# A change to a kernel

A Trainium2 kernel in Tile for eight cores. Each change is traced through the code before it is run; then its result is given, and at the end why.

## The inputs

From the reference program:

~~~python
D_MODEL = 1024
BATCH = 1
SEQ = 256
DEPTH = 2
N_A_LAYERS = DEPTH // 2
N_B_LAYERS = DEPTH - N_A_LAYERS
HG_HEADS = 8
HG_DK = D_MODEL // HG_HEADS
HG_DV = D_MODEL // HG_HEADS
HG_KEY = HG_HEADS * HG_DK
HG_VAL = HG_HEADS * HG_DV
HG_CHUNK = 64
ATT_HEADS = 8
ATT_HD = D_MODEL // ATT_HEADS
ATT_SCALE = ATT_HD ** -0.5
MOBA_BLOCK = 256
MOBA_TOPK = 3
Q_CHUNK = 16
NUM_BUCKETS = 32
MAX_DISTANCE = 1024
N_GROUPS = 4
EXPERTS_PER_GROUP = 8
N_EXPERTS = N_GROUPS * EXPERTS_PER_GROUP
EXPERT_TOPK = 2
EXPERT_FF = D_MODEL // 2
ROW_BLOCK = 128
EPS = 1e-6
kernel_name = 'hgrn2_moba_yoco_hmoe'
_drawn_inputs = setup_float32
def setup_float32(seed: int = 0) -> dict:
    key = jax.random.key(0)
    ks = jax.random.split(key, 24)
    def nrm(k, shape, scale):
        return jax.random.normal(k, shape, jnp.float32) * scale
    res = (2.0 * DEPTH) ** -0.5
    return {
        'x': nrm(ks[0], (BATCH, SEQ, D_MODEL), 1.0),
        'mix_norm': 1.0 + nrm(ks[1], (DEPTH, D_MODEL), 0.05),
        'ffn_norm': 1.0 + nrm(ks[2], (DEPTH, D_MODEL), 0.05),
        'hg_w_in': nrm(ks[3], (N_A_LAYERS, D_MODEL, 2 * HG_KEY + 2 * HG_VAL), D_MODEL ** -0.5),
        'hg_lb': nrm(ks[4], (N_A_LAYERS + 1, HG_KEY), 0.5),
        'hg_o_norm': 1.0 + nrm(ks[5], (N_A_LAYERS, HG_DV), 0.05),
        'hg_w_out': nrm(ks[6], (N_A_LAYERS, HG_VAL, D_MODEL), HG_VAL ** -0.5 * res),
        'kv_norm': 1.0 + nrm(ks[7], (D_MODEL,), 0.05),
        'w_kv': nrm(ks[8], (D_MODEL, 2 * ATT_HEADS * ATT_HD), D_MODEL ** -0.5),
        'k_norm': 1.0 + nrm(ks[9], (ATT_HD,), 0.05),
        'att_w_q': nrm(ks[10], (N_B_LAYERS, D_MODEL, ATT_HEADS * ATT_HD), D_MODEL ** -0.5),
        'q_norm': 1.0 + nrm(ks[11], (N_B_LAYERS, ATT_HD), 0.05),
        'att_w_o': nrm(ks[12], (N_B_LAYERS, ATT_HEADS * ATT_HD, D_MODEL), (ATT_HEADS * ATT_HD) ** -0.5 * res),
        'rel_bias': nrm(ks[13], (NUM_BUCKETS, ATT_HEADS), 0.5),
        'moe_w_group': nrm(ks[14], (DEPTH, D_MODEL, N_GROUPS), D_MODEL ** -0.5),
        'moe_b_group': nrm(ks[15], (DEPTH, N_GROUPS), 0.01),
        'moe_w_expert': nrm(ks[16], (DEPTH, D_MODEL, N_EXPERTS), D_MODEL ** -0.5),
        'moe_b_expert': nrm(ks[17], (DEPTH, N_EXPERTS), 0.01),
        'moe_w_in': nrm(ks[18], (DEPTH, N_EXPERTS, D_MODEL, 2 * EXPERT_FF), D_MODEL ** -0.5),
        'moe_w_out': nrm(ks[19], (DEPTH, N_EXPERTS, EXPERT_FF, D_MODEL), EXPERT_FF ** -0.5 * res),
    }
def setup_float32(seed=0):
    import zlib
    import numpy as np
    out = dict(_drawn_inputs(seed))
    spreads = {}
    factors = {'kv_norm': 4.582,
     'k_norm': 8.0,
     'q_norm': 5.829,
     'moe_b_group': 6.703,
     'moe_b_expert': 5.332}
    for name, (base, spread) in spreads.items():
        noise = np.random.default_rng([zlib.crc32(name.encode()), seed]).standard_normal(out[name].shape)
        drawn = base * np.exp(spread * noise) if base else spread * noise
        out[name] = __import__('jax').numpy.asarray(drawn.astype(out[name].dtype))
    for name, factor in factors.items():
        out[name] = (out[name] * factor).astype(out[name].dtype)
    return out
def setup_inputs():
    return {k: jnp.asarray(v).astype(jnp.bfloat16) for k, v in setup_float32(0).items()}
~~~

## The kernel

This version passes the check below.

~~~python
import numpy as np
import ml_dtypes
import concourse.bass as bass
from concourse import mybir
BF = mybir.dt.bfloat16
F32 = mybir.dt.float32
FR = mybir.dt.float32r
F16 = mybir.dt.float16
ALL = ("core_a", "core_b", "hbm")
RG = [list(range(8))]
AF = mybir.ActivationFunctionType
ALU = mybir.AluOpType
AX = mybir.AxisListType
EPS = 1e-6
FMIN = 0.004
BSTART = [0, 1, 2, 3, 4, 5, 6, 7, 8, 9, 10, 11, 12, 13, 14, 15, 16, 21, 27, 35, 46, 59, 77, 99, 128, 166, 216]
def input_shard_spec():
    return {
        "hg_lb": (None, ALL),
        "hg_w_out": (None, ALL, None),
        "att_w_q": (None, None, ALL),
        "att_w_o": (None, ALL, None),
        "rel_bias": (None, ALL),
        "moe_w_in": (None, ALL, None, None),
        "moe_w_out": (None, ALL, None, None),
    }
def _consts():
    p = np.arange(128)
    parts = {}
    parts["ident"] = np.eye(128)
    parts["anti"] = np.eye(128)[::-1]
    parts["ustrict"] = (p[:, None] < p[None, :]).astype(float)
    t = np.arange(256)
    m0 = (t[None, :] >= p[:, None]).astype(float)
    parts["cmask"] = m0
    i16 = np.arange(16)
    nm = np.where(i16[None, :] <= i16[:, None], 0.0, -30000.0).reshape(1, 256)
    parts["dmask"] = np.repeat(nm, 128, 0)
    parts["iota"] = np.repeat(np.arange(64)[None], 128, 0)
    parts["sel"] = (p[:, None] % 16 == np.arange(32)[None, :]).astype(float)
    off, pos = 0, {}
    for k, v in parts.items():
        pos[k] = (off, v.shape[1])
        off += v.shape[1]
    return np.concatenate(list(parts.values()), 1).astype(ml_dtypes.bfloat16), pos
def _bias_onehot():
    o = np.zeros((33, 384), np.float32)
    for i in range(384):
        d = 255 - i
        if d < 0:
            o[32, i] = -1e30
        else:
            b = max(k for k in range(27) if BSTART[k] <= d)
            o[b, i] = 1.0
    return o.astype(ml_dtypes.bfloat16)
def kernel(tc, ins, outs):
    nc = tc.nc
    V, S, G, T, SP = nc.vector, nc.scalar, nc.gpsimd, nc.tensor, nc.sync
    cnp, cpos = _consts()
    cdram = nc.inline_tensor(cnp, name="cst")
    ohdram = nc.inline_tensor(_bias_onehot(), name="boh")
    out = outs[0]
    pid = nc.sync.partition_id()
    from contextlib import ExitStack
    with ExitStack() as es:
        cp = es.enter_context(tc.sbuf_pool(name="cp", bufs=1))
        wp = es.enter_context(tc.sbuf_pool(name="wp", bufs=1))
        sb = es.enter_context(tc.sbuf_pool(name="sb", bufs=1))
        dr = es.enter_context(tc.tile_pool(name="dr", bufs=1, space=bass.MemoryType.DRAM))
        pp = es.enter_context(tc.psum_pool(name="pp", bufs=8))
        def psf(name):
            return pp.tile([128, 512], F32, name=name, tag="ps")
        def psb(name):
            return pp.tile([128, 1024], BF, name=name, tag="ps")
        def act6():
            i = mybir.InstLoadActFuncSet(name=nc.get_next_instruction_name(), act_func_set_id=6, engine=mybir.EngineType.Activation)
            return S.add_instruction(i)
        def after(x, y):
            tc.add_manual_dep(x.ins, y.ins.name, mybir.DependencyInfo(mybir.DependencyClass.Sync, mybir.DependencyReason.DATA), reason="order")
        ncst = cnp.shape[1]
        cst = cp.tile([128, ncst], BF, name="cst")
        xa = sb.tile([128, 2, 1024], BF, name="xa", tag="part")
        xsrc = ins["x"][0].rearrange("(a p) d -> p a d", a=2)
        SP.dma_start(out=xa[:, 0], in_=xsrc[:, 0])
        SP.dma_start(out=xa[:, 1], in_=xsrc[:, 1])
        SP.dma_start(out=cst[:, 0:128], in_=cdram[:, 0:128])
        nv = sb.tile([45, 128], BF, name="nv")
        SP.dma_start(out=nv[0:16], in_=ins["mix_norm"].rearrange("l (j p) -> (l j) p", p=128))
        SP.dma_start(out=nv[16:32], in_=ins["ffn_norm"].rearrange("l (j p) -> (l j) p", p=128))
        SP.dma_start(out=nv[32:40], in_=ins["kv_norm"].rearrange("(j p) -> j p", p=128))
        SP.dma_start(out=nv[40:42], in_=ins["hg_lb"][:, :])
        SP.dma_start(out=nv[42:43], in_=ins["hg_o_norm"][:, :])
        SP.dma_start(out=nv[43:44], in_=ins["q_norm"][:, :])
        SP.dma_start(out=nv[44:45], in_=ins["k_norm"].rearrange("(l c) -> l c", l=1))
        win = sb.tile([128, 8, 4, 128], BF, name="win", tag="win")
        wsrc = ins["hg_w_in"][0].rearrange("(j p) (s c) -> p j s c", j=8, s=4)
        for s_ in (1, 3, 0, 2):
            SP.dma_start(out=win[:, :, s_], in_=wsrc[:, :, s_, bass.ds(pid * 128, 128)])
        SP.dma_start(out=cst[:, 128:], in_=cdram[:, 128:])
        mset = {}
        for name, val in (("o1024", 1.0 / 1024), ("o128", 1.0 / 128), ("ones", 1.0)):
            mset[name] = cp.tile([128, 128], BF, name=name)
            G.memset(mset[name][:], val)
        def C(name, n=None):
            if name in mset:
                return mset[name][:, 0:n or 128]
            o, w = cpos[name]
            return cst[:, o:o + (n or w)]
        with nc.allow_non_contiguous_dma(reason="small vectors"):
            xo = sb.tile([32, 1024], BF, name="xo", tag="u2k")
            for a in range(2):
                SP.dma_start(out=xo[a * 16:(a + 1) * 16], in_=ins["x"][0, bass.ds(pid * 16 + a * 128, 16), :])
            wrb, rb = [], []
            for l in range(2):
                t = cp.tile([128, 8, 36], BF, name=f"wrb{l}")
                SP.dma_start(out=t[:, :, 0:4], in_=ins["moe_w_group"][l].rearrange("(j p) e -> p j e", j=8))
                SP.dma_start(out=t[:, :, 4:36], in_=ins["moe_w_expert"][l].rearrange("(j p) e -> p j e", j=8))
                wrb.append(t)
                t = cp.tile([32, 36], BF, name=f"rb{l}")
                SP.dma_start(out=t[:, 0:4], in_=ins["moe_b_group"][l:l + 1].to_broadcast([32, 4]))
                SP.dma_start(out=t[:, 4:36], in_=ins["moe_b_expert"][l:l + 1].to_broadcast([32, 32]))
                rb.append(t)
            relb = cp.tile([33, 1], BF, name="relb")
            G.memset(relb[:], 1.0)
            SP.dma_start(out=relb[0:32], in_=ins["rel_bias"][:, :])
            boh = cp.tile([33, 384], BF, name="boh")
            SP.dma_start(out=boh[:], in_=ohdram[:, :])
            vr = psf("vr")
            T.matmul(vr[0:1, 0:384], relb[:], boh[:], start=True, stop=True)
            vrow = sb.tile([1, 384], BF, name="vrow")
            V.tensor_copy(vrow[:], vr[0:1, 0:384])
            vd = dr.tile([1, 384], BF, name="vd")
            S.dma_start(out=vd[:], in_=vrow[:])
            H = cp.tile([128, 2, 256], BF, name="H")
            for a in range(2):
                vap = vd[0:1, 0:256]
                S.dma_start(out=H[:, a, 0:128 * (a + 1)], in_=bass.AP(vap.tensor, vap.offset + 128 - 128 * a, [[1, 128], [1, 128 * (a + 1)]]))
        wi, wo = {}, {}
        NSLOT = 16
        WINDOW = 4
        flight = []
        def stream(dst, src):
            d = SP.dma_start(out=dst, in_=src)
            if len(flight) >= WINDOW:
                tc.add_manual_dep(d.ins, flight[-WINDOW].ins.name,
                                  mybir.DependencyInfo(mybir.DependencyClass.Sync, mybir.DependencyReason.DATA),
                                  reason="bounded stream")
            flight.append(d)
        def wchunk(i, name):
            return wp.tile([128, 4, 1024], BF, name=name, tag=f"w{i % NSLOT}")
        def load_expert(l, e):
            i = (l * 4 + e) * 3
            src = ins["moe_w_in"][l, e].rearrange("(j p) f -> p j f", j=8)
            halves = []
            for c in range(2):
                t = wchunk(i + c, f"wi{l}{e}{c}")
                for h in range(4):
                    stream(t[:, h], src[:, 4 * c + h])
                halves.append(t)
            b = wchunk(i + 2, f"wo{l}{e}")
            src = ins["moe_w_out"][l, e].rearrange("(f p) d -> p f d", p=128)
            for h in range(4):
                stream(b[:, h], src[:, h])
            wi[l, e], wo[l, e] = halves, b
        who = cp.tile([128, 1024], BF, name="who")
        stream(who[:], ins["hg_w_out"][0])
        wao = cp.tile([128, 1024], BF, name="wao")
        for e in range(4):
            load_expert(0, e)
        ld6 = act6()
        nvp = psb("nvp")
        T.transpose(nvp[:, 0:45], nv[:], C("ident", 45)[0:45])
        nvT = cp.tile([128, 45], F32, name="nvT")
        V.tensor_copy(nvT[:], nvp[:, 0:45])
        ffn = [nvT[:, 16 + 8 * l:24 + 8 * l] for l in range(2)]
        mxn, kvn = nvT[:, 8:16], nvT[:, 32:40]
        lbd = cp.tile([128, 4], F32, name="lbd")
        V.tensor_tensor(lbd[:, 0:1], nvT[:, 41:42], nvT[:, 40:41], ALU.subtract)
        S.activation(lbd[:, 1:2], lbd[:, 0:1], AF.Exp)
        lbr = cp.tile([128, 4], F32, name="lbr")
        V.tensor_scalar(lbd[:, 2:3], lbd[:, 1:2], 1.0, None, ALU.add)
        V.reciprocal(lbr[:, 3:4], lbd[:, 2:3])
        V.tensor_scalar(lbr[:, 0:1], lbr[:, 3:4], FMIN, None, ALU.max)
        V.tensor_scalar(lbr[:, 1:2], lbr[:, 3:4], -1.0, 1.0, ALU.mult, ALU.add)
        vec = nvT[:, 42:45]
        G.tensor_scalar(nvT[:, 43:44], nvT[:, 43:44], float(128.0 ** -0.5), None, ALU.mult)
        wr = []
        for l in range(2):
            t = cp.tile([128, 8, 36], F32, name=f"wr{l}")
            G.tensor_tensor(t[:], wrb[l][:], ffn[l].unsqueeze(2).to_broadcast([128, 8, 36]), ALU.mult)
            wr.append(t)
        onesf = cp.tile([128, 1], F32, name="onesf")
        G.memset(onesf[:], 1.0)
        epst = cp.tile([128, 1], F32, name="epst")
        G.memset(epst[:], EPS)
        def rsqrt(dst, src, tmp, scale=1.0):
            S.activation(tmp, src, AF.Ln, bias=epst[0:tmp.shape[0]], scale=scale)
            S.activation(dst, tmp, AF.Exp, scale=-0.5)
        ss = sb.tile([128, 2], F32, name="ss")
        junk = sb.tile([128, 1024], BF, name="junk", tag="hrow")
        hT0 = sb.tile([128, 8, 256], F16, name="hT0", tag="b4c")
        idh = cp.tile([128, 128], F16, name="idh")
        G.tensor_copy(idh[:], C("ident"))
        for a in range(2):
            S.activation(junk[:], xa[:, a], AF.Square, accum_out=ss[:, a:a + 1])
        rs0 = sb.tile([128, 2], F32, name="rs0")
        xn = sb.tile([128, 2, 1024], F16, name="xn", tag="b4b")
        rr = sb.tile([128, 2], F32, name="rr")
        for a in range(2):
            rsqrt(rr[:, a:a + 1], ss[:, a:a + 1], rs0[:, a:a + 1], 1.0 / 1024)
            V.tensor_scalar(xn[:, a], xa[:, a], rr[:, a:a + 1], None, ALU.mult)
            pt = pp.tile([128, 1024], F16, name=f"xt{a}", tag="ps")
            ptv = pt[:].rearrange("p (j t) -> p j t", j=8)
            for j in range(8):
                T.transpose(ptv[:, j], xn[:, a, j * 128:(j + 1) * 128], idh[:])
            V.tensor_tensor(hT0[:, :, a * 128:(a + 1) * 128], ptv, nvT[:, 0:8].unsqueeze(2).to_broadcast([128, 8, 128]), ALU.mult)
        fg = psf("fg")
        qv = psf("qv")
        for dst, s_ in ((fg[:, 0:256], 1), (fg[:, 256:512], 3), (qv[:, 0:256], 0)):
            for j in range(8):
                T.matmul(dst, win[:, j, s_], hT0[:, j], start=j == 0, stop=j == 7)
        for a in range(2):
            for j in range(8):
                T.matmul(qv[:, 256 + a * 128:384 + a * 128], hT0[:, j, a * 128:(a + 1) * 128], win[:, j, 2], start=j == 0, stop=j == 7)
        xres = cp.tile([128, 8, 32], F32, name="xres0", tag="xr0")
        pt = psb("xot")
        ptv = pt[:, 0:256].rearrange("p (j t) -> p j t", j=8)
        for j in range(8):
            T.transpose(ptv[:, j], xo[:, j * 128:(j + 1) * 128], C("ident", 32)[0:32])
        V.tensor_copy(xres[:], ptv)
        kD = sb.tile([128, 16, 256], FR, name="kD", tag="win")
        G.memset(kD[:, 0:4, 64:128].bitcast(F32), 0.0)
        G.memset(kD[:, 8:12, 192:256].bitcast(F32), 0.0)
        ef = sb.tile([128, 2, 256], F32, name="ef", tag="e2k")
        u = sb.tile([128, 2, 256], F32, name="u", tag="u2k")
        lf = sb.tile([128, 256], F32, name="lf", tag="t1a")
        kk = sb.tile([128, 256], F32, name="kk", tag="t1b")
        fgv = fg[:].rearrange("p (s t) -> p s t", s=2)
        for i in range(2):
            S.activation(ef[:, i], fgv[:, i], AF.Exp, scale=-1.0)
            V.tensor_scalar(ef[:, i], ef[:, i], 1e30, None, ALU.min)
            S.activation(u[:, i], ef[:, i], AF.Ln, bias=1.0)
            if i == 0:
                S.activation(lf[:], ef[:, 0], AF.Ln, bias=1.0, scale=lbr[:, 0:1])
                V.tensor_tensor(lf[:], lf[:], u[:, 0], ALU.subtract)
            S.activation(u[:, i], u[:, i], AF.Exp, scale=-1.0)
        V.tensor_scalar(kk[:], u[:, 0], -1.0, 1.0, ALU.mult, ALU.add)
        V.tensor_scalar(kk[:], kk[:], lbr[:, 1:2], None, ALU.mult)
        bb = sb.tile([128, 16, 16], F32, name="bb")
        V.tensor_tensor_scan(bb[:].rearrange("p i r -> p (i r)"), onesf[:].to_broadcast([128, 256]), lf[:], 0.0, ALU.mult, ALU.add)
        bl = sb.tile([128, 16, 16], F32, name="bl", tag="t1a")
        V.tensor_tensor(bl[:], bb[:], bb[:, :, 7:8].to_broadcast([128, 16, 16]), ALU.subtract)
        pv = sb.tile([128, 16], F32, name="pv")
        G.tensor_copy(pv[:], bb[:, :, 7])
        dd = sb.tile([128, 16, 16], F32, name="dd", tag="dd")
        G.tensor_tensor(dd[:], pv[:].unsqueeze(2).to_broadcast([128, 16, 16]), pv[:].unsqueeze(1).to_broadcast([128, 16, 16]), ALU.subtract)
        G.tensor_tensor(dd[:], dd[:], C("dmask").rearrange("p (i r) -> p i r", i=16), ALU.add)
        eqk = sb.tile([128, 2, 256], F32, name="eqk", tag="e2k")
        D = sb.tile([128, 16, 16], F32, name="D", tag="D")
        blf = bl[:].rearrange("p i r -> p (i r)")
        S.activation(eqk[:, 0], blf, AF.Exp, scale=-1.0)
        S.activation(eqk[:, 1], blf, AF.Exp)
        S.activation(D[:], dd[:], AF.Exp)
        V.tensor_tensor(kk[:], kk[:], eqk[:, 0], ALU.mult)
        kl = kk[:].rearrange("p (i r) -> p i r", r=16)
        qs = sb.tile([128, 256], FR, name="qs", tag="xo")
        V.scalar_tensor_tensor(qs[:], qv[:, 0:256], float(128.0 ** -0.5), eqk[:, 1], ALU.mult, ALU.mult)
        vv = sb.tile([128, 256], FR, name="vv", tag="vv")
        S.copy(vv[:], qv[:, 256:512])
        gon = sb.tile([128, 256], F32, name="gon", tag="gon")
        V.scalar_tensor_tensor(gon[:], fg[:, 256:512], vec[:, 0:1], u[:, 1], ALU.mult, ALU.mult)
        kDv = kD[:].rearrange("p i (j r) -> p i j r", r=16)
        for g, eng in ((0, V), (1, G), (2, G), (3, V)):
            nJ = 4 * (g + 1)
            eng.tensor_tensor(
                kDv[:, 4 * g:4 * g + 4, 0:nJ],
                kl[:, 0:nJ].unsqueeze(1).to_broadcast([128, 4, nJ, 16]),
                D[:, 4 * g:4 * g + 4, 0:nJ].unsqueeze(3).to_broadcast([128, 4, nJ, 16]),
                ALU.mult)
        sc = psf("sc")
        for I in range(16):
            T.matmul(sc[:, 16 * I:16 * I + 16], kD[:, I, 0:128], qs[:, 16 * I:16 * I + 16], start=True, stop=True)
            if I >= 8:
                T.matmul(sc[:, 128 + 16 * I:144 + 16 * I], kD[:, I, 128:256], qs[:, 16 * I:16 * I + 16], start=True, stop=True)
        sT = sb.tile([128, 384], FR, name="sT")
        V.tensor_tensor(sT[:, 0:256], sc[:, 0:256], C("cmask"), ALU.mult)
        V.tensor_tensor(sT[:, 256:384], sc[:, 256:384], C("cmask", 128), ALU.mult)
        oT = psf("oT")
        T.matmul(oT[:, 0:256], vv[:, 0:128], sT[:, 0:256], start=True, stop=False)
        T.matmul(oT[:, 128:256], vv[:, 128:256], sT[:, 256:384], start=False, stop=True)
        osq = sb.tile([128, 256], BF, name="osq", tag="osq")
        S.activation(osq[:], oT[:, 0:256], AF.Square)
        om = psf("om")
        T.matmul(om[:, 0:256], C("o128"), osq[:], start=True, stop=True)
        orr = sb.tile([128, 256], F32, name="orr", tag="t1a")
        rsqrt(orr[:], om[:, 0:256], orr[:])
        ogf = sb.tile([128, 256], F32, name="ogf", tag="t1b")
        V.tensor_tensor(ogf[:], oT[:, 0:256], gon[:], ALU.mult)
        og = sb.tile([128, 256], F16, name="og", tag="og")
        V.tensor_tensor(og[:], ogf[:], orr[:], ALU.mult)
        def project_out(ogT, w, part):
            for a in range(2):
                for h in range(2):
                    ps = psf(f"po{a}{h}")
                    T.matmul(ps[:], ogT[:, a * 128:(a + 1) * 128], w[:, h * 512:(h + 1) * 512], start=True, stop=True)
                    if h == 0:
                        S.copy(part[:, a, 0:512], ps[:])
                    else:
                        V.tensor_copy(part[:, a, 512:1024], ps[:])
        def a2a_sum(part, xold, tag):
            rcv = sb.tile([128, 2, 1024], F16, name=f"rcv{tag}", tag="b4b")
            with tc.collective(replica_groups=RG, shared_outs=[rcv[:]], sems=1) as cc:
                (recv,) = cc.sems
                inc = cc.remote_dma_broadcast_einops(rcv[:], part[:], remote_sem=recv, rearrange="R (S q) a c -> S (R q) a c")
                cc.wait_inc(recv, inc, acquire=[rcv[:]])
            ps = psf(f"as{tag}")
            psv = ps[:, 0:256].rearrange("p (j t) -> p j t", j=8)
            for j in range(8):
                for a in range(2):
                    T.matmul(psv[:, j, a * 16:(a + 1) * 16], rcv[:, a, j * 128:(j + 1) * 128], C("sel", 16), start=True, stop=True)
            xnew = cp.tile([128, 8, 32], F32, name=f"xres{tag}", tag="xr" + ("0" if tag[0] == "m" else "1"))
            V.tensor_tensor(xnew[:], xold[:], psv, ALU.add)
            return xnew
        def rstd_T(x, tag):
            sq = sb.tile([128, 256], BF, name=f"sq{tag}", tag="sq")
            S.activation(sq[:], x[:].rearrange("p j t -> p (j t)"), AF.Square)
            ps = psf(f"ms{tag}")
            for j in range(8):
                T.matmul(ps[:, 0:32], C("o1024"), sq[:, j * 32:(j + 1) * 32], start=j == 0, stop=j == 7)
            r = sb.tile([128, 32], F32, name=f"rs{tag}", tag="rst")
            rsqrt(r[:], ps[:, 0:32], r[:])
            return r[:].unsqueeze(1).to_broadcast([128, 8, 32])
        def moe(l, x):
            r = rstd_T(x, f"m{l}")
            xnf = sb.tile([128, 8, 32], F32, name=f"xnf{l}", tag="xnf")
            V.tensor_tensor(xnf[:], x[:], r, ALU.mult)
            lg = psf(f"lg{l}")
            for j in range(8):
                T.matmul(lg[0:32, 0:36], xnf[:, j], wr[l][:, j], start=j == 0, stop=j == 7)
            hT = sb.tile([128, 8, 32], BF, name=f"hT{l}", tag="hTb")
            V.tensor_tensor(hT[:], xnf[:], ffn[l].unsqueeze(2).to_broadcast([128, 8, 32]), ALU.mult)
            pt = psb(f"ht{l}")
            for j in range(8):
                T.transpose(pt[0:32, j * 128:(j + 1) * 128], hT[:, j], C("ident"))
            hrow = sb.tile([32, 1024], BF, name=f"hrow{l}", tag="hrow")
            S.copy(hrow[:, 0:512], pt[0:32, 0:512])
            V.tensor_copy(hrow[:, 512:1024], pt[0:32, 512:1024])
            hall = sb.tile([128, 2, 1024], BF, name=f"hall{l}", tag="b4a")
            with tc.collective(replica_groups=RG, shared_outs=[hall[:]], sems=1) as cc:
                (recv,) = cc.sems
                inc = cc.remote_dma_broadcast_einops(hall[:], hrow[:], remote_sem=recv, repeat="R (a q) c -> S (R q) a c", sizes={"a": 2})
                cc.wait_inc(recv, inc, acquire=[hall[:]])
            lgs = sb.tile([32, 36], F32, name=f"lgs{l}", tag="lgs")
            V.tensor_tensor(lgs[:], lg[0:32, 0:36], rb[l][:], ALU.add)
            gm = sb.tile([32, 8], F32, name=f"gm{l}", tag="gm")
            V.tensor_reduce(gm[:, 0:1], lgs[:, 0:4], axis=AX.X, op=ALU.max)
            geq = sb.tile([32, 4], F32, name=f"geq{l}", tag="geq")
            V.tensor_scalar(geq[:], lgs[:, 0:4], gm[:, 0:1], 1e30, ALU.is_lt, ALU.mult)
            em = sb.tile([32, 4, 8], F32, name=f"em{l}", tag="em")
            V.tensor_tensor(em[:], lgs[:, 4:36].rearrange("t (g e) -> t g e", g=4), geq[:].unsqueeze(2).to_broadcast([32, 4, 8]), ALU.subtract)
            emf = em[:].rearrange("t g e -> t (g e)")
            m8 = sb.tile([32, 8], F32, name=f"m8{l}", tag="m8")
            V.max(m8[:], emf)
            ng = sb.tile([32, 4], F32, name=f"ng{l}", tag="ng")
            V.tensor_scalar(ng[:, 0:1], gm[:, 0:1], -1.0, None, ALU.mult)
            V.tensor_scalar(ng[:, 1:2], m8[:, 0:1], -1.0, None, ALU.mult)
            eg = sb.tile([32, 4], F32, name=f"eg{l}", tag="eg")
            gs = sb.tile([32, 4], F32, name=f"gs{l}", tag="gs")
            S.activation(eg[:], lgs[:, 0:4], AF.Exp, bias=ng[:, 0:1], accum_out=gs[:, 0:1])
            e2 = sb.tile([32, 2], F32, name=f"e2{l}", tag="e2")
            S.activation(e2[:, 0:1], m8[:, 1:2], AF.Exp, bias=ng[:, 1:2])
            ee = sb.tile([32, 32], F32, name=f"ee{l}", tag="ee")
            S.activation(ee[:], emf, AF.Exp, bias=ng[:, 1:2])
            S.activation(e2[:, 1:2], ee[:, 0:1], AF.Silu)
            V.scalar_tensor_tensor(gs[:, 1:2], e2[:, 0:1], 1.0, gs[:, 0:1], ALU.add, ALU.mult)
            V.reciprocal(gs[:, 2:3], gs[:, 1:2])
            sel = sb.tile([32, 32], F32, name=f"sel{l}", tag="selw")
            V.tensor_scalar(sel[:], emf, m8[:, 1:2], gs[:, 2:3], ALU.is_ge, ALU.mult)
            wd = sb.tile([32, 32], F32, name=f"wd{l}", tag="wd")
            V.tensor_tensor(wd[:], sel[:], ee[:], ALU.mult)
            W4 = sb.tile([128, 2, 4], F32, name=f"W4{l}", tag="W4")
            with tc.collective(replica_groups=RG, shared_outs=[W4[:]], sems=1) as cc:
                (recv,) = cc.sems
                inc = cc.remote_dma_broadcast_einops(W4[:], wd[:], remote_sem=recv, rearrange="R (a q) (S e) -> S (R q) a e", sizes={"a": 2})
                cc.wait_inc(recv, inc, acquire=[W4[:]])
            W4f = W4[:].rearrange("p a e -> p (a e)")
            M = sb.tile([128, 8], BF, name=f"M{l}", tag="M")
            V.tensor_scalar(M[:], W4f, 0.0, None, ALU.is_gt)
            pos = psf(f"pos{l}")
            T.matmul(pos[:, 0:8], C("ustrict"), M[:], start=True, stop=False)
            T.matmul(pos[:, 4:8], C("ones"), M[:, 0:4], start=False, stop=True)
            posm = sb.tile([128, 8], F32, name=f"posm{l}", tag="posm")
            V.tensor_scalar(posm[:], W4f, 0.0, 1000.0, ALU.is_le, ALU.mult)
            V.tensor_tensor(posm[:], posm[:], pos[:, 0:8], ALU.add)
            Sm = sb.tile([128, 8, 64], BF, name=f"Sm{l}", tag="Sm")
            V.tensor_tensor(Sm[:], C("iota").unsqueeze(1).to_broadcast([128, 8, 64]), posm[:].unsqueeze(2).to_broadcast([128, 8, 64]), ALU.is_equal)
            Sw = sb.tile([128, 8, 64], BF, name=f"Sw{l}", tag="Sw")
            G.tensor_tensor(Sw[:], Sm[:], W4f.unsqueeze(2).to_broadcast([128, 8, 64]), ALU.mult)
            xe = sb.tile([128, 8, 256], BF, name=f"xe{l}", tag="b4b")
            for jj in range(4):
                ps = psf(f"xd{l}{jj}")
                for k in range(2):
                    j = 2 * jj + k
                    for a in range(2):
                        T.matmul(ps[:, k * 256:(k + 1) * 256], hall[:, a, j * 128:(j + 1) * 128],
                                 Sm[:, a * 4:(a + 1) * 4].rearrange("p e s -> p (e s)"), start=a == 0, stop=a == 1)
                dst = xe[:, 2 * jj:2 * jj + 2].rearrange("p k s -> p (k s)")
                if jj % 2 == 0:
                    S.copy(dst, ps[:])
                else:
                    V.tensor_copy(dst, ps[:])
            ptw = psb(f"swt{l}")
            for a in range(2):
                for pr in range(2):
                    T.transpose(ptw[:, pr * 256 + a * 128:pr * 256 + (a + 1) * 128],
                                Sw[:, a * 4 + pr * 2:a * 4 + pr * 2 + 2].rearrange("p e s -> p (e s)"), C("ident"))
            SwT = sb.tile([128, 2, 256], BF, name=f"SwT{l}", tag="SwT")
            S.copy(SwT[:].rearrange("p a b -> p (a b)"), ptw[:, 0:512])
            ys = sb.tile([128, 2, 1024], BF, name=f"ys{l}", tag="b4c")
            acts = []
            for e in range(4):
                hu = psf(f"hu{l}{e}")
                for fb in range(8):
                    for j in range(8):
                        T.matmul(hu[:, fb * 64:(fb + 1) * 64], wi[l, e][j // 4][:, j % 4, fb * 128:(fb + 1) * 128],
                                 xe[:, j, e * 64:(e + 1) * 64], start=j == 0, stop=j == 7)
                th = sb.tile([128, 256], F32, name=f"th{l}{e}", tag=("t1a", "t1b")[e % 2])
                si = S.activation(th[:], hu[:, 0:256], AF.Silu)
                if e == 3 and l == 0:
                    ld = act6()
                    after(ld, si)
                ac = sb.tile([128, 4, 64], BF, name=f"ac{l}{e}", tag=f"ac{e}")
                V.tensor_tensor(ac[:].rearrange("p f s -> p (f s)"), th[:], hu[:, 256:512], ALU.mult)
                acts.append(ac)
                if e % 2 == 1:
                    pr = e // 2
                    for h in range(2):
                        py = psf(f"y{l}{pr}{h}")
                        for fb in range(4):
                            for k in range(2):
                                T.matmul(py[k * 64:(k + 1) * 64, :], acts[pr * 2 + k][:, fb], wo[l, pr * 2 + k][:, fb, h * 512:(h + 1) * 512],
                                         start=fb == 0, stop=fb == 3)
                        dst = ys[:, pr, h * 512:(h + 1) * 512]
                        src = py[:]
                        if h == 0:
                            S.copy(dst, src)
                        else:
                            V.tensor_copy(dst, src)
            part = sb.tile([128, 2, 1024], F16, name=f"pm{l}", tag="part")
            for a in range(2):
                for h in range(2):
                    ps = psf(f"cb{l}{a}{h}")
                    for pr in range(2):
                        T.matmul(ps[:], SwT[:, pr, a * 128:(a + 1) * 128], ys[:, pr, h * 512:(h + 1) * 512], start=pr == 0, stop=pr == 1)
                    if h == 0:
                        S.copy(part[:, a, 0:512], ps[:])
                    else:
                        V.tensor_copy(part[:, a, 512:1024], ps[:])
            return a2a_sum(part, x, f"m{l}")
        part = sb.tile([128, 2, 1024], F16, name="ph", tag="part")
        project_out(og, who, part)
        xres = a2a_sum(part, xres, "h")
        wkv = cp.tile([128, 8, 2, 128], F16, name="wkvh")
        wq = cp.tile([128, 8, 128], F16, name="wqh")
        wraw = sb.tile([128, 8, 3, 128], BF, name="wraw", tag="win")
        ksrc = ins["w_kv"].rearrange("(j p) (s c) -> p j s c", j=8, s=2)
        stream(wraw[:, :, 0], ins["att_w_q"][0].rearrange("(j p) c -> p j c", j=8))
        for s_ in range(2):
            stream(wraw[:, :, 1 + s_], ksrc[:, :, s_, bass.ds(pid * 128, 128)])
        stream(wao[:], ins["att_w_o"][0])
        for e in range(4):
            load_expert(1, e)
        xres = moe(0, xres)
        G.tensor_tensor(wkv[:].rearrange("p j s c -> p j (s c)"), wraw[:, :, 1:3].rearrange("p j s c -> p j (s c)"), kvn.unsqueeze(2).to_broadcast([128, 8, 256]), ALU.mult)
        G.tensor_tensor(wq[:], wraw[:, :, 0], mxn.unsqueeze(2).to_broadcast([128, 8, 128]), ALU.mult)
        r = rstd_T(xres, "a")
        xnT = sb.tile([128, 8, 32], F16, name="xnT")
        V.tensor_tensor(xnT[:], xres[:], r, ALU.mult)
        xall = sb.tile([128, 8, 256], F16, name="xall", tag="b4a")
        with tc.collective(replica_groups=RG, shared_outs=[xall[:]], sems=1) as cc:
            (recv,) = cc.sems
            inc = cc.remote_dma_broadcast_einops(xall[:], xnT[:].rearrange("p j t -> p (j t)"), remote_sem=recv, repeat="R p f -> S p R f")
            cc.wait_inc(recv, inc, acquire=[xall[:]])
        xv = xall[:].rearrange("p r (j a q) -> p j a r q", j=8, a=2)
        qk = psf("qk")
        for i, w in ((0, wq[:]), (1, wkv[:, :, 0])):
            for j in range(8):
                T.matmul(qk[:, i * 256:(i + 1) * 256], w[:, j], xv[:, j], start=j == 0, stop=j == 7)
        va = psf("va")
        for j in range(8):
            T.matmul(va[:, 0:256], wkv[:, j, 1], xv[:, j], start=j == 0, stop=j == 7)
        qsq = sb.tile([128, 512], BF, name="qsq", tag="t1a")
        S.activation(qsq[:], qk[:], AF.Square)
        qm = psf("qm")
        T.matmul(qm[:], C("o128"), qsq[:], start=True, stop=True)
        qr = sb.tile([128, 512], F32, name="qr", tag="e2k")
        rsqrt(qr[:], qm[:], qr[:])
        qn = sb.tile([128, 2, 256], F16, name="qn", tag="D")
        for i in range(2):
            V.scalar_tensor_tensor(qn[:, i], qk[:, i * 256:(i + 1) * 256], vec[:, 1 + i:2 + i], qr[:, i * 256:(i + 1) * 256], ALU.mult, ALU.mult)
        vb = sb.tile([128, 256], BF, name="vb", tag="osq")
        vT = sb.tile([128, 256], BF, name="vT", tag="vv")
        S.copy(vT[:], va[:, 0:256])
        vtp = psb("vtp")
        for a in range(2):
            T.transpose(vtp[:, a * 128:(a + 1) * 128], vT[:, a * 128:(a + 1) * 128], C("ident"))
        S.copy(vb[:], vtp[:, 0:256])
        nmx = sb.tile([128, 2], F32, name="nmx")
        den = sb.tile([128, 2], F32, name="den")
        rden = sb.tile([128, 2], F32, name="rden")
        P = sb.tile([128, 2, 256], BF, name="P", tag="dd")
        ppt = psb("ppt")
        for a in range(2):
            st = psf(f"st{a}")
            nk = 128 * (a + 1)
            T.matmul(st[:, 0:nk], C("anti"), H[:, a, 0:nk], start=True, stop=False)
            T.matmul(st[:, 0:nk], qn[:, 0, a * 128:(a + 1) * 128], qn[:, 1, 0:nk], start=False, stop=True)
            V.tensor_reduce(nmx[:, a:a + 1], st[:, 0:nk], axis=AX.X, op=ALU.max, negate=True)
            S.activation(P[:, a, 0:nk], st[:, 0:nk], AF.Exp, bias=nmx[:, a:a + 1], accum_out=den[:, a:a + 1])
            V.reciprocal(rden[:, a:a + 1], den[:, a:a + 1])
            V.tensor_scalar(P[:, a, 0:nk], P[:, a, 0:nk], rden[:, a:a + 1], None, ALU.mult)
            for k in range(a + 1):
                T.transpose(ppt[:, (a + k) * 128:(a + k + 1) * 128], P[:, a, k * 128:(k + 1) * 128], C("ident"))
        PT = sb.tile([128, 384], BF, name="PT", tag="gon")
        V.tensor_copy(PT[:], ppt[:, 0:384])
        oa = psf("oa")
        T.matmul(oa[:, 0:256], vb[:, 0:128], PT[:, 0:256], start=True, stop=False)
        T.matmul(oa[:, 128:256], vb[:, 128:256], PT[:, 256:384], start=False, stop=True)
        oab = sb.tile([128, 256], F16, name="oab", tag="og")
        V.tensor_copy(oab[:], oa[:, 0:256])
        part = sb.tile([128, 2, 1024], F16, name="pa", tag="part")
        project_out(oab, wao, part)
        xres = a2a_sum(part, xres, "a")
        xres = moe(1, xres)
        xb = sb.tile([128, 8, 32], BF, name="xb")
        V.tensor_copy(xb[:], xres[:])
        pt = psb("fo")
        for j in range(8):
            T.transpose(pt[0:32, j * 128:(j + 1) * 128], xb[:, j], C("ident"))
        fin = sb.tile([32, 1024], BF, name="fin", tag="hrow")
        S.copy(fin[:, 0:512], pt[0:32, 0:512])
        V.tensor_copy(fin[:, 512:1024], pt[0:32, 512:1024])
        fall = sb.tile([128, 2, 1024], BF, name="fall", tag="b4a")
        with tc.collective(replica_groups=RG, shared_outs=[fall[:]], sems=1) as cc:
            (recv,) = cc.sems
            inc = cc.remote_dma_broadcast_einops(fall[:], fin[:], remote_sem=recv, repeat="R (a q) c -> S (R q) a c", sizes={"a": 2})
            cc.wait_inc(recv, inc, acquire=[fall[:]])
        SP.dma_start(out=out[0].rearrange("(a p) d -> p a d", a=2), in_=fall[:])
~~~

## The check

Each version is built for the chip and then run in the instruction-level simulator with its race detector on. The run must end, and the outputs must be finite and agree with the reference within bounds. A version can fail by a data race, a semaphore race, a deadlock, NaN or inf, wrong values, a read of memory that it has not written, or a refusal by the build. The simulator fills memory that was never written with NaN and refuses most reads of bytes that still belong to an earlier tile. Tile gives a tile its slot at its first write; tiles of one tag take their slots in the order in which the code first writes them, while other ready work may be reordered; a deadlock over slots is found when the kernel is built. The race detector takes semaphore waits and drains, with what follows from them, as order. Queue order serves between TensorE's matmuls and transposes, except in the row-tile case below; on another engine it does not order a compute instruction's write after an earlier compute instruction's read, whatever the distance. It also counts as data races, when nothing orders them, two engines on one PSUM bank and 32-partition quadrant, reads included; two matmuls from different row tiles of one tiling mode into one bank and quadrant; and two Pool instructions in which different Q7 cores both read or both write the same 16 partitions, the cores being counted from each operand's start partition. A wait on an engine's compute instruction covers its earlier compute instructions. Most reads of SBUF or PSUM bytes last written under another tensor's name are refused, padding included.

## Change 1, to the kernel above

~~~diff
--- before.py
+++ after.py
@@ -125,16 +125,6 @@
             SP.dma_start(out=relb[0:32], in_=ins["rel_bias"][:, :])
             boh = cp.tile([33, 384], BF, name="boh")
             SP.dma_start(out=boh[:], in_=ohdram[:, :])
-            vr = psf("vr")
-            T.matmul(vr[0:1, 0:384], relb[:], boh[:], start=True, stop=True)
-            vrow = sb.tile([1, 384], BF, name="vrow")
-            V.tensor_copy(vrow[:], vr[0:1, 0:384])
-            vd = dr.tile([1, 384], BF, name="vd")
-            S.dma_start(out=vd[:], in_=vrow[:])
-            H = cp.tile([128, 2, 256], BF, name="H")
-            for a in range(2):
-                vap = vd[0:1, 0:256]
-                S.dma_start(out=H[:, a, 0:128 * (a + 1)], in_=bass.AP(vap.tensor, vap.offset + 128 - 128 * a, [[1, 128], [1, 128 * (a + 1)]]))
         wi, wo = {}, {}
         NSLOT = 16
         WINDOW = 4
@@ -191,6 +181,8 @@
             wr.append(t)
         onesf = cp.tile([128, 1], F32, name="onesf")
         G.memset(onesf[:], 1.0)
+        idf = cp.tile([128, 128], F32, name="idf")
+        G.tensor_copy(idf[:], C("ident"))
         epst = cp.tile([128, 1], F32, name="epst")
         G.memset(epst[:], EPS)
         def rsqrt(dst, src, tmp, scale=1.0):
@@ -277,6 +269,16 @@
                 kl[:, 0:nJ].unsqueeze(1).to_broadcast([128, 4, nJ, 16]),
                 D[:, 4 * g:4 * g + 4, 0:nJ].unsqueeze(3).to_broadcast([128, 4, nJ, 16]),
                 ALU.mult)
+        vr = psf("vr")
+        T.matmul(vr[0:1, 0:384], relb[:], boh[:], start=True, stop=True)
+        vrow = sb.tile([1, 384], BF, name="vrow")
+        V.tensor_copy(vrow[:], vr[0:1, 0:384])
+        vd = dr.tile([1, 384], BF, name="vd")
+        S.dma_start(out=vd[:], in_=vrow[:])
+        H = cp.tile([128, 2, 256], BF, name="H")
+        for a in range(2):
+            vap = vd[0:1, 0:256]
+            S.dma_start(out=H[:, a, 0:128 * (a + 1)], in_=bass.AP(vap.tensor, vap.offset + 128 - 128 * a, [[1, 128], [1, 128 * (a + 1)]]))
         sc = psf("sc")
         for I in range(16):
             T.matmul(sc[:, 16 * I:16 * I + 16], kD[:, I, 0:128], qs[:, 16 * I:16 * I + 16], start=True, stop=True)
@@ -307,12 +309,15 @@
                         S.copy(part[:, a, 0:512], ps[:])
                     else:
                         V.tensor_copy(part[:, a, 512:1024], ps[:])
-        def a2a_sum(part, xold, tag):
+        def a2a_rows(part, tag):
             rcv = sb.tile([128, 2, 1024], F16, name=f"rcv{tag}", tag="b4b")
-            with tc.collective(replica_groups=RG, shared_outs=[rcv[:]], sems=1) as cc:
+            with tc.collective(replica_groups=RG, shared_outs=[rcv[:]], sems=1, stream="s") as cc:
                 (recv,) = cc.sems
                 inc = cc.remote_dma_broadcast_einops(rcv[:], part[:], remote_sem=recv, rearrange="R (S q) a c -> S (R q) a c")
                 cc.wait_inc(recv, inc, acquire=[rcv[:]])
+            return rcv
+        def a2a_sum(part, xold, tag):
+            rcv = a2a_rows(part, tag)
             ps = psf(f"as{tag}")
             psv = ps[:, 0:256].rearrange("p (j t) -> p j t", j=8)
             for j in range(8):
@@ -346,7 +351,7 @@
             S.copy(hrow[:, 0:512], pt[0:32, 0:512])
             V.tensor_copy(hrow[:, 512:1024], pt[0:32, 512:1024])
             hall = sb.tile([128, 2, 1024], BF, name=f"hall{l}", tag="b4a")
-            with tc.collective(replica_groups=RG, shared_outs=[hall[:]], sems=1) as cc:
+            with tc.collective(replica_groups=RG, shared_outs=[hall[:]], sems=1, stream="h") as cc:
                 (recv,) = cc.sems
                 inc = cc.remote_dma_broadcast_einops(hall[:], hrow[:], remote_sem=recv, repeat="R (a q) c -> S (R q) a c", sizes={"a": 2})
                 cc.wait_inc(recv, inc, acquire=[hall[:]])
@@ -379,7 +384,7 @@
             wd = sb.tile([32, 32], F32, name=f"wd{l}", tag="wd")
             V.tensor_tensor(wd[:], sel[:], ee[:], ALU.mult)
             W4 = sb.tile([128, 2, 4], F32, name=f"W4{l}", tag="W4")
-            with tc.collective(replica_groups=RG, shared_outs=[W4[:]], sems=1) as cc:
+            with tc.collective(replica_groups=RG, shared_outs=[W4[:]], sems=1, stream="w") as cc:
                 (recv,) = cc.sems
                 inc = cc.remote_dma_broadcast_einops(W4[:], wd[:], remote_sem=recv, rearrange="R (a q) (S e) -> S (R q) a e", sizes={"a": 2})
                 cc.wait_inc(recv, inc, acquire=[W4[:]])
@@ -456,7 +461,7 @@
                         S.copy(part[:, a, 0:512], ps[:])
                     else:
                         V.tensor_copy(part[:, a, 512:1024], ps[:])
-            return a2a_sum(part, x, f"m{l}")
+            return part
         part = sb.tile([128, 2, 1024], F16, name="ph", tag="part")
         project_out(og, who, part)
         xres = a2a_sum(part, xres, "h")
@@ -470,14 +475,14 @@
         stream(wao[:], ins["att_w_o"][0])
         for e in range(4):
             load_expert(1, e)
-        xres = moe(0, xres)
+        xres = a2a_sum(moe(0, xres), xres, "m0")
         G.tensor_tensor(wkv[:].rearrange("p j s c -> p j (s c)"), wraw[:, :, 1:3].rearrange("p j s c -> p j (s c)"), kvn.unsqueeze(2).to_broadcast([128, 8, 256]), ALU.mult)
         G.tensor_tensor(wq[:], wraw[:, :, 0], mxn.unsqueeze(2).to_broadcast([128, 8, 128]), ALU.mult)
         r = rstd_T(xres, "a")
         xnT = sb.tile([128, 8, 32], F16, name="xnT")
         V.tensor_tensor(xnT[:], xres[:], r, ALU.mult)
         xall = sb.tile([128, 8, 256], F16, name="xall", tag="b4a")
-        with tc.collective(replica_groups=RG, shared_outs=[xall[:]], sems=1) as cc:
+        with tc.collective(replica_groups=RG, shared_outs=[xall[:]], sems=1, stream="x") as cc:
             (recv,) = cc.sems
             inc = cc.remote_dma_broadcast_einops(xall[:], xnT[:].rearrange("p j t -> p (j t)"), remote_sem=recv, repeat="R p f -> S p R f")
             cc.wait_inc(recv, inc, acquire=[xall[:]])
@@ -531,18 +536,31 @@
         part = sb.tile([128, 2, 1024], F16, name="pa", tag="part")
         project_out(oab, wao, part)
         xres = a2a_sum(part, xres, "a")
-        xres = moe(1, xres)
-        xb = sb.tile([128, 8, 32], BF, name="xb")
-        V.tensor_copy(xb[:], xres[:])
-        pt = psb("fo")
-        for j in range(8):
-            T.transpose(pt[0:32, j * 128:(j + 1) * 128], xb[:, j], C("ident"))
-        fin = sb.tile([32, 1024], BF, name="fin", tag="hrow")
-        S.copy(fin[:, 0:512], pt[0:32, 0:512])
-        V.tensor_copy(fin[:, 512:1024], pt[0:32, 512:1024])
+        part = moe(1, xres)
+        fps = [psf(f"fo{h}") for h in range(2)]
+        xrp = sb.tile([128, 8, 2, 32], F32, name="xrp", tag="e2k")
+        G.memset(xrp[:], 0.0)
+        G.tensor_copy(xrp[:, :, :, 0:16], xres[:].rearrange("p j (a q) -> p j a q", a=2))
+        for h in range(2):
+            for a in range(2):
+                for j in range(4):
+                    T.matmul(fps[h][a * 32:(a + 1) * 32, j * 128:(j + 1) * 128], xrp[:, 4 * h + j, a], idf[:],
+                             start=j == 0, stop=False)
+        rcv = a2a_rows(part, "m1")
+        fin = sb.tile([64, 1024], BF, name="fin", tag="hrow")
+        for h in range(2):
+            for a in range(2):
+                T.matmul(fps[h][a * 32:(a + 1) * 32, :], C("sel"), rcv[:, a, h * 512:(h + 1) * 512], start=False, stop=True)
+            if h == 0:
+                S.copy(fin[:, 0:512], fps[h][0:64, :])
+            else:
+                V.tensor_copy(fin[:, 512:1024], fps[h][0:64, :])
         fall = sb.tile([128, 2, 1024], BF, name="fall", tag="b4a")
-        with tc.collective(replica_groups=RG, shared_outs=[fall[:]], sems=1) as cc:
-            (recv,) = cc.sems
-            inc = cc.remote_dma_broadcast_einops(fall[:], fin[:], remote_sem=recv, repeat="R (a q) c -> S (R q) a c", sizes={"a": 2})
-            cc.wait_inc(recv, inc, acquire=[fall[:]])
-        SP.dma_start(out=out[0].rearrange("(a p) d -> p a d", a=2), in_=fall[:])
+        with tc.collective(replica_groups=RG, shared_outs=[fall[:]], sems=2, stream="f") as cc:
+            for a in range(2):
+                cc.remote_dma_broadcast_einops(fall[:, a], fin[a * 32:a * 32 + 16], remote_sem=cc.sems[a], repeat="R q c -> S (R q) c")
+            for a in range(2):
+                cc.wait_inc(cc.sems[a], 16, acquire=[fall[:, a]])
+        osrc = out[0].rearrange("(a p) d -> p a d", a=2)
+        for a in range(2):
+            SP.dma_start(out=osrc[:, a], in_=fall[:, a])
~~~

### Trace

1. The hunks, in order:
   - The `vr`/`vrow`/`vd`/`H` block leaves the input section. This touches the `ps` tag order and the ACT DMA queue.
   - `idf`, [128,128] F32, is added in `cp`, written by Pool from `C("ident")`.
   - The `vr` block returns before `sc`, outside `allow_non_contiguous_dma`.
   - `a2a_sum` is split into `a2a_rows` (with `stream="s"`) and the summing part.
   - The `hall`, `W4` and `xall` collectives get streams "h", "w" and "x".
   - `moe` returns `part`, and the layer 0 call wraps it in `a2a_sum`.
   - The tail holds `fps` (two banks), `xrp` (tag e2k), `fin` [64,1024] (tag hrow) and `fall`, with two semaphores and two output DMAs.

2. Moved `vr` block. The order of `ps` first writes becomes nvp, xt0, xt1, fg, qv, xot, vr, sc. `vr` is the seventh tile of eight slots, so its slot is free at once. `relb` (memset 1.0, then DMA into rows 0..31) and `boh` are still loaded earlier under their own names. The chain is matmul, then `V.tensor_copy(vrow...)`, then DMA to `vd`, then DMA to `H`. The first reader of `H` is the `C("anti")` matmul for `st0`, far later. `H[:, 0, 128:256]` stays unwritten, and `H[:, a, 0:nk]` with nk=128 at a=0 does not read it.

3. Does leaving the non-contiguous context matter? The `vrow` to `vd` copy is one row of 384 contiguous elements. The `H` load has source `[[1,128],[1,128*(a+1)]]` with last step 1, and its destination rows are contiguous too. The overlapping rows are on the source side, where the Trainium skill's DMA page allows repetition. The ACT queue waits for `vrow`, which needs TensorE and VectorE work that does not depend on later ACT work. No cycle appears.

4. Space. `idf` adds 128*4 = 512 bytes per partition. The removed `xb` held 8*32*2 = 512 bytes. `xrp` is 8*2*32*4 = 2048 bytes, equal to `ef` and `qr` in tag e2k. `fin` keeps 2048 bytes per partition. The sum does not grow.

5. `idf` and `xrp` producers. `G.tensor_copy(idf[:], C("ident"))` reads `cst[:, 0:128]`, loaded by its own DMA; both operands are in SBUF, legal for Pool. `G.memset(xrp[:], 0.0)` covers all 512 elements, then the copy fills `[:, :, :, 0:16]` from `xres`. Both Pool instructions start at partition 0, so each core rewrites its own partitions. The slot comes from `qr`, last read by the `qn` operations, before moe(1).

6. Residual matmuls. For h=0, a=0, j=0 the stationary is `xrp[:, 0, 0]`, [128,32], the moving operand is `idf`, and the output is `fps[0][0:32, 0:128]`, start true. The product is the transpose: row q, column p. Then j=1..3 go to columns 128:256, 256:384 and 384:512 with start false. Would these add to stale data? The PSUM page of the Trainium skill states that a `first_mm` clears the bits over the whole 2 KiB bank in each quadrant written, and that a later write finding clear bits overwrites. So j=1..3 overwrite, then set bits.

7. For a=1 the output is partitions 32:64, quadrant 1; its j=0 start clears that quadrant only, so quadrant 0's sums keep their bits. The last trip, h=1, a=1, j=3, takes `xrp[:, 7, 1]` into `fps[1][32:64, 384:512]`. All contractions use 128 rows, so only column tiles differ, not row tiles; TensorE writes land in issue order. Do the scheduled matmuls keep j=0 first? `hu` already relies on that same order for its shared bank.

8. Sum matmuls. `C("sel")` is [128,32] with ones at p%16 == column; columns 16..31 are all zero. `rcv[:, a, h*512:...]` is [128,512] F16. bf16 stationary with F16 moving already occurs with `win` and `hT0`. Output rows q=0..15 receive the sum over the eight senders, rows 16..31 add 0. N=512 fp32 is exactly one bank. Bits are set from step 6, so start false accumulates onto the residual. The result is row a*32+q, token a*128+16*pid+q: the old sum in another layout.

9. Evacuation. `S.copy` reads `fps[0][0:64]` and `V.tensor_copy` reads `fps[1][0:64]`: different banks, every row and column written. TensorE writes `fps[1]` while ScalarE reads `fps[0]`, again different banks. The two banks are held across `a2a_rows`, which allocates no PSUM. They are first written after the four `cb` tiles, whose slots free through copies alone. No slot cycle is found.

10. Streams. The streams divide collectives formerly on the default one. Could a peer overwrite a live buffer? `rcv` uses b4b after `xe`, `hall`/`xall`/`fall` use b4a in turn, and each is declared in `shared_outs`. Collectives have ready signals that peers wait for, so the slot is released before a remote write. Repeated "s" uses are tied by data: h, m0, a, m1 each feed the next. How streams assign semaphores is not printed; nothing visible overlaps two uses of one stream.

11. Tail collective. For a=0 the source is `fin[0:16]`, for a=1 `fin[32:48]`; eight senders of 16 rows fill the 128 rows of `fall[:, a]`. Each half has its own semaphore, so one half's increments cannot meet the other's wait. The wait is `cc.wait_inc(cc.sems[a], 16, acquire=[fall[:, a]])`, where every other site passes the returned `inc`. Is 16 the full count? The Trainium skill says a DMA completes with 16 increments, but gives no per-receiver count for this broadcast. Sixteen engines shared over eight destinations would give 2 per sender, and 8*2 = 16. The call's printed lines neither confirm nor deny this.

12. Output. `osrc[:, a]` from `fall[:, a]` follows the acquire of the same half; rows a*128+p match (R q). The two DMAs write disjoint rows of `out`.

13. Weighing. PSUM order, layout, slots and space close. The riskiest access is the output DMA's read of `fall[:, a]`, guarded by `cc.wait_inc(cc.sems[a], 16, acquire=[fall[:, a]])`; a different true count would bring a semaphore fault or a hang. With nothing printed against 16, the forecast is a pass, with that constant as the main residual risk.

Verdict before the run: it passes the check (chance of passing: 70 in 100).

### Result

The version passed the check.

## Why change 1 passed

A near version read memory that it had not written, or went out of bounds:

~~~text
concourse.bass_interp.WorkerFailure: Worker process crashed during simulation: 1 (exit code 1), 2 (exit code 1), 3 (exit code 1), 4 (exit code 1), 6 (exit code 1), 7 (exit code 1)
Worker 1 raised RuntimeError: Attempt to read data for psum tensor fo0_1599 (id: 73) accessed memory that's potentially conflicting with
- hu12_1424 (line 72, id: 65)
(The other workers' errors are in this exception's `raised`, and on stderr.)
~~~

From that version to this one:

~~~diff
--- before.py
+++ after.py
@@ -539,8 +539,11 @@
         part = moe(1, xres)
         fps = [psf(f"fo{h}") for h in range(2)]
+        xrp = sb.tile([128, 8, 2, 32], F32, name="xrp", tag="e2k")
+        G.memset(xrp[:], 0.0)
+        G.tensor_copy(xrp[:, :, :, 0:16], xres[:].rearrange("p j (a q) -> p j a q", a=2))
         for h in range(2):
             for a in range(2):
                 for j in range(4):
-                    T.matmul(fps[h][a * 32:a * 32 + 16, j * 128:(j + 1) * 128], xres[:, 4 * h + j, a * 16:(a + 1) * 16], idf[:],
+                    T.matmul(fps[h][a * 32:(a + 1) * 32, j * 128:(j + 1) * 128], xrp[:, 4 * h + j, a], idf[:],
                              start=j == 0, stop=False)
         rcv = a2a_rows(part, "m1")
~~~

The place most likely to break is the accumulation into `fps[h]`. The sum matmul writes 32 rows per `a` with `start=False`, so it adds to what those rows hold wherever their written-bits are set, and the evacuation reads `fps[0][0:64, :]`.

In the near version the residual matmuls wrote only `a * 32:a * 32 + 16`, so rows 16..31 and 48..63 had not been written under `fo0` when the sum matmul came. Counting `ps` tiles, hu12, hu13, the two y tiles and the four cb tiles are eight, so `fo0` takes hu12's slot: the tensor the message names. The reader is likely the sum matmul, since the PSUM page of the skill sets `has_written` on the whole 32-partition quadrant and a later `start=False` write then adds to stale data; the message does not name the instruction.

Here `xrp` supplies 32 columns, `G.memset(xrp[:], 0.0)` zeroes columns 16..31, and the output is `a * 32:(a + 1) * 32`, so all 64 rows are written before any read.

The rule comes from the check and the message: most reads of bytes last written under another tensor's name are refused. The hand-written 16 is also right: a `repeat=` push adds 2 from each of 8 senders, and this core's later reads and writes of `fall[:, a]` wait on it.

The trace in hindsight. Steps 5 to 9 decided it: "covers all 512 elements", the 32-row output and "every row and column written" are the lines that keep stale `hu12` rows out. Step 13 nevertheless named the `fall` wait, not these padding rows, as the riskiest access. Step 11 reached 16 by a guess about engines; the settled count, 2 from each of 8 senders, confirms the number. Step 10 rested on unprinted stream handling, and step 7 closed j=0 order by pointing at `hu`. The pass shows that neither is faulted by the check; neither was run on a chip.

To carry over. When PSUM accumulation with `start=False` or an evacuation spans more partitions than the first matmul wrote, check that the opening matmuls cover every row of the quadrant that is later read, padding rows included.
